# A change to a kernel

A Trainium2 kernel in Tile. Each change is traced through the code before it is run; then its result is given, and at the end why.

## The inputs

From the reference program:

~~~python
D_MODEL = 2048
BATCH = 1
SEQ = 256
DEPTH = 1
HEAD_DIM = 128
N_HEADS_SB = 8
N_HEADS_DSA = 8
N_IDX_HEADS = 16
IDX_DIM = 64
TOPK_MAX = 256
D_FF = 5632
CONV_WIDTH = 3
N_BUCKETS = 32
MAX_DISTANCE = 128
Q_BLOCK = 128
EPS = 1e-6
W_SB = N_HEADS_SB * HEAD_DIM
W_DSA = N_HEADS_DSA * HEAD_DIM
IN_SIZES = (W_SB, W_SB, W_SB, W_DSA, W_DSA, W_DSA,
            N_IDX_HEADS * IDX_DIM, IDX_DIM, N_IDX_HEADS, D_MODEL, D_MODEL)
P_IN = 3 * W_SB + 3 * W_DSA + N_IDX_HEADS * IDX_DIM + IDX_DIM + N_IDX_HEADS + 2 * D_MODEL
N_MIXERS = 3
GLA_HEADS = 4
GLA_DK = D_MODEL // 2
GLA_DV = D_MODEL
GLA_HK = GLA_DK // GLA_HEADS
GLA_HV = GLA_DV // GLA_HEADS
GLA_RANK = 16
GLA_TAU = 16.0
GLA_CHUNK = 64
GLA_IN = 2 * GLA_DK + 2 * GLA_DV + GLA_RANK
POOL_WINDOWS = (2, 4, 8, 16)
POOL_GROUPS = 4
POOL_GW = D_MODEL // POOL_GROUPS
DIFF_HEADS = 8
DIFF_HD = D_MODEL // DIFF_HEADS // 2
DIFF_VD = 2 * DIFF_HD
REL_BUCKETS = 32
REL_MAX_DIST = 128
N_GLA = (DEPTH + 2) // N_MIXERS
def setup_inputs(seed=0):
    out = dict(first_inputs(seed))
    for name, value in second_inputs(seed + 1).items():
        if name != "x":
            out[name + "_2"] = value
    return out
def setup_inputs(seed=0):
    import zlib
    import numpy as np
    out = dict(_drawn_inputs(seed))
    spreads = {}
    factors = {'b_ada': 3.927, 'conv_b': 8.0, 'gla_b_a_2': 3.24, 'gla_g_norm_2': 6.832}
    for name, (base, spread) in spreads.items():
        noise = np.random.default_rng([zlib.crc32(name.encode()), seed]).standard_normal(out[name].shape)
        drawn = base * np.exp(spread * noise) if base else spread * noise
        out[name] = __import__('jax').numpy.asarray(drawn.astype(out[name].dtype))
    for name, factor in factors.items():
        out[name] = (out[name] * factor).astype(out[name].dtype)
    return out
~~~

## The kernel

This version passes the check below.

~~~python
from collections import deque
from contextlib import ExitStack
import numpy as np
import concourse.bass as bass
import concourse.tile as tile
from concourse import mybir
from concourse._compat import with_exitstack
F32 = mybir.dt.float32
F32R = mybir.dt.float32r
I32 = mybir.dt.int32
AF = mybir.ActivationFunctionType
ALU = mybir.AluOpType
P = 128
S = 256
D = 2048
KD = D // P
FF = 5632
KF = FF // P
NH = 8
NIX = 16
TOPK = 64
EPS = 1e-6
NEG = -1e30
QSCALE = 128.0 ** -0.5
N_SLOTS = 65
LEVELS = (128, 64, 32, 16, 8, 4, 2, 1)
class Core:
    def __init__(self, ctx, tc, ap):
        self.tc, self.nc, self.ap = tc, tc.nc, ap
        self.wp = ctx.enter_context(tc.tile_pool(name="wp", bufs=3))
        self.cp = ctx.enter_context(tc.tile_pool(name="cp", bufs=1))
        self.sp = ctx.enter_context(tc.tile_pool(name="sp", bufs=3))
        self.ar = ctx.enter_context(tc.tile_pool(name="ar", bufs=1))
        self.dp = ctx.enter_context(tc.tile_pool(name="dp", bufs=1, space=bass.MemoryType.DRAM))
        self.ps = ctx.enter_context(tc.tile_pool(name="ps", bufs=4, space=bass.MemoryType.PSUM))
        self.slots = deque(range(N_SLOTS))
        self.held = {}
        self.bg = deque()
        self.modq = deque()
        self.colq = deque()
        self.rate = self.credit = 0.0
        self.mark = None
        self.dso, self.sbo = [None] * NH, [None] * NH
    def alloc(self, dt=F32):
        i = self.slots.popleft()
        t = self.ar.tile([P, 512], dt, name=f"slot{i}", tag=f"slot{i}", bufs=1)
        self.held[id(t)] = (i, t)
        return t
    def big(self, dt=F32):
        return self.ar.tile([P, 2048], dt, name="big", tag="big", bufs=1)
    def free(self, *ts):
        for t in ts:
            self.slots.append(self.held.pop(id(t))[0])
    def scr(self, n):
        if n <= S:
            return self.sp.tile([P, S], F32, name="t1", tag="t1", bufs=6)
        return self.sp.tile([P, 512], F32, name="t2", tag="t2", bufs=4)[:, :n]
    def acc(self):
        return self.ps.tile([P, 2, S], F32, name="acc", tag="acc", bufs=4)
    def misc(self):
        return self.ps.tile([P, 512], F32, name="misc", tag="misc", bufs=4)
    def pump(self, n=1):
        for _ in range(n):
            if self.bg:
                self.bg.popleft()()
    def drain(self):
        while self.bg:
            self.bg.popleft()()
    def raw(self):
        return self.wp.tile([P, 1024], F32, name="raw", tag="raw", bufs=4)
    def weights(self, src, n):
        nc = self.nc
        with self.tc.high_priority(offset=120):
            raw = self.raw()
            nc.sync.dma_start(raw[:, :n], src)
            hi = self.wp.tile([P, 1024], F32R, name="hi", tag="hi", bufs=4)
            lo = self.wp.tile([P, 1024], F32R, name="lo", tag="lo", bufs=4)
            self.mark = nc.scalar.copy(hi[:, :n], raw[:, :n])
            nc.vector.tensor_sub(lo[:, :n], raw[:, :n], hi[:, :n])
        self.credit += self.rate
        if self.credit >= 1.0:
            self.credit -= 1.0
            self.mod_step()
        return hi, lo
    def tile_mm(self, acc, hi, lo, x, j, first, last):
        def wide(start, stop):
            self.nc.tensor.matmul(acc, hi, x, start=start, stop=stop, skip_group_check=True)
        def narrow(stop):
            self.nc.tensor.matmul(acc[:, 1], lo, x[:, 0], start=False, stop=stop, skip_group_check=True)
        if j % 4 < 2 or first:
            wide(first, False)
            narrow(last)
        else:
            narrow(False)
            wide(False, last)
    def dense_b(self, src, kt, hs, evac, pump=0):
        acc = self.acc()
        k = 0
        while k < kt:
            kn = min(8, kt - k)
            hi, lo = self.weights(src[:, k * P:(k + kn) * P], kn * P)
            for j in range(kn):
                w = slice(j * P, (j + 1) * P)
                self.tile_mm(acc, hi[:, w], lo[:, w], hs[k + j], j, k + j == 0, k + j == kt - 1)
            k += kn
            self.pump(pump)
        evac(acc)
    def mm3(self, out, hi, lo, x, first, last):
        nc = self.nc
        mm = dict(skip_group_check=True)
        nc.tensor.matmul(out, hi, x[:, 0], start=first, stop=False, **mm)
        nc.tensor.matmul(out, hi, x[:, 1], start=False, stop=False, **mm)
        nc.tensor.matmul(out, lo, x[:, 0], start=False, stop=last, **mm)
    def dense_3(self, src, kt, hs, evac, pump=0):
        acc = self.acc()[:, 0]
        for k in range(0, kt, 8):
            hi, lo = self.weights(src[:, k * P:(k + 8) * P], 1024)
            for j in range(8):
                w = slice(j * P, (j + 1) * P)
                self.mm3(acc, hi[:, w], lo[:, w], hs[k + j], k + j == 0, k + j == kt - 1)
            self.pump(pump)
        evac(acc)
    def dense_wide(self, src, kt, hs, evacs, pump=0):
        nc = self.nc
        nn = len(evacs)
        kn = 8 // nn
        accs = [self.acc() for _ in evacs]
        for k0 in range(0, kt, kn):
            hi, lo = self.weights(src[:, k0 * nn * P:(k0 + kn) * nn * P], 1024)
            for j in range(8):
                k, acc = k0 + j // nn, accs[j % nn]
                w = slice(j * P, (j + 1) * P)
                self.tile_mm(acc, hi[:, w], lo[:, w], hs[k], j, k == 0, k == kt - 1)
            self.pump(pump)
        for acc, evac in zip(accs, evacs):
            evac(acc)
    def dense_a(self, src, hs, evac, pump=0):
        nc = self.nc
        a2 = (self.acc(), self.acc())
        for kp in range(KD // 2):
            hi, lo = self.weights(src[:, kp * 1024:(kp + 1) * 1024], 1024)
            for j in range(2):
                k = 2 * kp + j
                w = slice(j * 512, (j + 1) * 512)
                for t in range(2):
                    tt = slice(t * P, (t + 1) * P)
                    o = a2[t].rearrange("p a b -> p (a b)")
                    nc.tensor.matmul(o, hs[k][:, 0, tt], hi[:, w], start=(k == 0), stop=False)
                    nc.tensor.matmul(o, hs[k][:, 0, tt], lo[:, w], start=False, stop=False)
                    nc.tensor.matmul(o, hs[k][:, 1, tt], hi[:, w], start=False, stop=(k == KD - 1))
            if kp % 2:
                self.pump(pump)
        for t in range(2):
            evac(t, a2[t].rearrange("p a b -> p (a b)"))
    def evac_sum(self, out, acc, r=None, scale=1.0):
        nc = self.nc
        t = self.scr(256)
        nc.scalar.copy(t, acc[:, 1])
        nc.vector.tensor_add(out, acc[:, 0], t)
        if r is not None:
            nc.vector.scalar_tensor_tensor(out, out, scale, r, op0=ALU.mult, op1=ALU.mult)
    def put_split(self, dst, src):
        nc = self.nc
        nc.scalar.copy(dst[:, :S], src)
        nc.vector.tensor_sub(dst[:, S:], src, dst[:, :S])
    @staticmethod
    def hl(slot):
        return slot.rearrange("p (a b) -> p a b", a=2)
    def mod_fetch(self, offset=120):
        if not self.modq:
            return
        ci, j = self.modq.popleft()
        with self.tc.high_priority(offset=offset):
            col = self.wp.tile([P, D], F32, name="col", tag="col", bufs=2)
            self.nc.sync.dma_start(col, self.ap["w_ada"][ci * KD + j])
        self.colq.append((ci, j, col))
    def mod_reduce(self):
        ci, j, col = self.colq.popleft()
        n = ci * KD + j
        self.nc.vector.tensor_tensor_reduce(out=col, in0=col, in1=self.c_act, scale=1.0,
                                            scalar=self.vec["b_ada"][:, n:n + 1], op0=ALU.mult, op1=ALU.add,
                                            accum_out=self.mod[ci][:, j:j + 1])
        return ci, j
    def mod_step(self):
        self.mod_fetch()
        if self.colq and (len(self.colq) > 1 or not self.modq):
            self.mod_reduce()
    def stat_begin(self, two=False):
        self.st = self.alloc()
        self.st_two, self.st_n = two, 0
    def stat_add(self, x, k, g=None):
        nc = self.nc
        w = 512 if self.st_two else S
        self.sq = dst = self.st if self.st_n == 0 else self.scr(w)
        nc.scalar.activation(dst[:, :S], x, AF.Square)
        if self.st_two:
            nc.scalar.activation(dst[:, S:], x, AF.Square, scale=g[:, k:k + 1])
        if 0 < self.st_n < KD - 1:
            nc.vector.tensor_add(self.st[:, :w], self.st[:, :w], dst[:, :w])
        self.st_n += 1
        if self.st_n == KD - 2 and self.mark is not None:
            with self.tc.issue_after(self.mark.ins):
                nc.scalar.activation(self.warm, self.eps, AF.Sqrt)
    def rstd(self, out, ms, dim):
        nc = self.nc
        nc.scalar.activation(out, ms, AF.Sqrt, bias=self.eps, scale=1.0 / dim)
        nc.vector.reciprocal(out, out)
    def spread(self, out, col):
        nc = self.nc
        m = self.misc()
        dg = self.scr(256)
        for t in range(2):
            c = slice(t * P, (t + 1) * P)
            nc.vector.tensor_scalar_mul(dg[:, c], self.ident, col[:, t:t + 1])
        nc.tensor.matmul(m[:, :S], self.ones, dg, start=True, stop=True)
        nc.scalar.copy(out, m[:, :S])
    def keep_warm(self, n):
        m = self.misc()
        for _ in range(n):
            self.nc.tensor.matmul(m[:, :P], self.ones, self.ones, start=True, stop=True)
    def token_sums(self, out, parts):
        for i, st in enumerate(parts):
            self.nc.tensor.matmul(out, self.ones, st, start=(i == 0), stop=(i == len(parts) - 1))
    def stat_end(self):
        nc = self.nc
        m = self.misc()
        self.rs = self.alloc()
        r1, r2 = self.rs[:, :S], self.rs[:, S:]
        if not self.st_two:
            self.token_sums(m[:, :S], (self.st[:, :S], self.sq[:, :S]))
            self.keep_warm(20)
            self.free(self.st)
            self.rstd(r1, m[:, :S], D)
            return r1
        for i, st in enumerate((self.st, self.sq)):
            for q in range(4):
                nc.tensor.matmul(m[:, q:q + 1], st[:, q * P:(q + 1) * P], self.ones[:, 0:1],
                                 start=(i == 0 and q == 0), stop=(i == 1 and q == 3), skip_group_check=True)
        self.free(self.st)
        self.rt = self.sp.tile([P, 4], F32, name="rt", tag="rt", bufs=2)
        rt = self.rt
        self.rstd(rt[:, :2], m[:, :2], D)
        nc.vector.tensor_mul(rt[:, 2:4], rt[:, :2], rt[:, :2])
        nc.vector.tensor_mul(rt[:, 2:4], rt[:, 2:4], m[:, 2:4])
        self.rstd(rt[:, 2:4], rt[:, 2:4], D)
        nc.vector.tensor_mul(rt[:, 2:4], rt[:, 2:4], rt[:, :2])
        self.spread(r2, rt[:, 2:4])
        self.spread(r1, rt[:, :2])
        return r1, r2
    def h_mod(self, x, k, rstd, g, sh):
        nc = self.nc
        u = self.scr(256)
        gc, sc = g[:, k:k + 1], sh[:, k:k + 1]
        nc.vector.scalar_tensor_tensor(u, x, gc, rstd, op0=ALU.mult, op1=ALU.mult)
        s = self.alloc(F32R)
        nc.scalar.activation(s[:, :S], u, AF.Identity, bias=sc)
        nc.vector.scalar_tensor_tensor(s[:, S:], u, sc, s[:, :S], op0=ALU.add, op1=ALU.subtract)
        return s
    def h_scaled(self, x, gc):
        nc = self.nc
        s = self.alloc(F32R)
        nc.scalar.activation(s[:, :S], x, AF.Copy, scale=gc)
        nc.vector.scalar_tensor_tensor(s[:, S:], x, gc, s[:, :S], op0=ALU.mult, op1=ALU.subtract)
        return s
    def setup(self):
        nc, ap = self.nc, self.ap
        self.ones = self.cp.tile([P, P], F32, name="ones")
        nc.vector.memset(self.ones, 1.0)
        self.eps = self.cp.tile([P, 1], F32, name="eps")
        nc.vector.memset(self.eps, EPS)
        self.warm = self.cp.tile([P, 1], F32, name="warm")
        self.mod = [self.cp.tile([P, KD], F32, name=f"mod{i}") for i in range(6)]
        self.c_act = self.big()
        nc.scalar.preload_act_table_set("silu_and_others")
        with self.tc.high_priority(offset=2000):
            nc.sync.dma_start(self.c_act[0:1, :], ap["c"])
        self.vec = {}
        off = 0
        self.vt = self.cp.tile([P, sum(w for _, w in VECS)], F32, name="vecs")
        for n, w in VECS:
            self.vec[n] = self.vt[:, off:off + w]
            off += w
    def load_consts(self):
        nc, ap = self.nc, self.ap
        cst = self.cp.tile([P, 512], F32, name="cst")
        nc.sync.dma_start(cst, ap["cst"])
        self.ident, self.tri, self.u2, self.ut = cst[:, :128], cst[:, 128:256], cst[:, 256:512], cst[:, 256:384]
    def rel_bias(self):
        nc, ap = self.nc, self.ap
        oh = self.alloc()
        nc.sync.dma_start(oh[:32, :383], ap["onehot"])
        rb = self.cp.tile([32, NH], F32, name="rb")
        nc.sync.dma_start(rb, ap["rel_bias"])
        RP = P // NH
        g = self.dp.tile([P, NH, 383], F32, name="skew")
        rows_of = g.rearrange("p c q -> (p c q)")
        self.bias = [self.alloc() for _ in range(4)]
        def rows():
            rep = self.scr(256)[:, :P]
            nc.vector.tensor_copy(rep[:32, :].rearrange("p (h r) -> p h r", h=NH),
                                  rb.unsqueeze(2).broadcast_to([32, NH, RP]))
            m = self.misc()
            nc.tensor.matmul(m[:, :383], rep[:32, :], oh[:32, :383], start=True, stop=True)
            e = self.scr(384)
            nc.scalar.copy(e[:, :383], m[:, :383])
            nc.sync.dma_start(g, e[:, :383].unsqueeze(1).broadcast_to([P, NH, 383]))
            self.free(oh)
        def head(h):
            at = h * P * 383 + 127
            src = rows_of[at:at + P * 382].rearrange("(p q) -> p q", q=382)[:, :S]
            nc.sync.dma_start(self.bias[h // 2][:, (h % 2) * S:(h % 2 + 1) * S], src)
        return [rows] + [lambda h=h: head(h) for h in range(NH)]
    def ix_prepare(self, kw, qix):
        nc = self.nc
        self.qix, self.kw = qix, kw
        self.kdup = self.alloc()
        nc.sync.dma_start(self.kdup[64:128, :S], kw[0:64, :S])
        m = self.misc()
        self.wix = self.cp.tile([P, 2, NIX], F32, name="wix")
        for t in range(2):
            nc.tensor.transpose(m[:, t * P:(t + 1) * P], kw[:, t * P:(t + 1) * P], self.ident)
        nc.scalar.mul(self.wix, m[:, :256].rearrange("p (a b) -> p a b", a=2)[:, :, 64:64 + NIX], NIX ** -0.5)
        self.score = self.alloc()
    def ix_head(self, h):
        nc = self.nc
        lo = (h % 2) * 64
        pr = slice(lo, lo + 64)
        q = self.qix[h // 4][pr, ((h // 2) % 2) * S:((h // 2) % 2 + 1) * S]
        k = self.kdup[pr, :S] if lo else self.kw[pr, :S]
        m = self.misc()
        nc.tensor.matmul(m[:, :256], q[:, P:], k, start=True, stop=True)
        nc.tensor.matmul(m[:, 256:384], q[:, :P], k[:, :P], start=True, stop=True)
        r = self.scr(384)
        nc.scalar.activation(r, m[:, :384], AF.Relu, scale=64 ** -0.5)
        for t, c in ((1, slice(0, 256)), (0, slice(256, 384))):
            w = self.wix[:, t, h:h + 1]
            if h == 0:
                nc.vector.tensor_scalar_mul(self.score[:, c], r[:, c], w)
            else:
                nc.vector.scalar_tensor_tensor(self.score[:, c], r[:, c], w, self.score[:, c], op0=ALU.mult,
                                               op1=ALU.add)
    def ix_fill(self):
        self.nc.vector.tensor_add(self.score[:, :384], self.score[:, :384], self.cneg[:, :384])
        self.free(*self.qix, self.kw, self.kdup)
    def ix_round(self, i):
        nc = self.nc
        for c in (slice(0, 256), slice(256, 384)):
            m8 = self.sp.tile([P, 8], F32, name="m8", tag="m8", bufs=4)
            nc.vector.max(m8, self.score[:, c])
            nc.vector.match_replace(self.score[:, c], m8, self.score[:, c], -3e38)
    def ix_select(self):
        nc = self.nc
        nc.vector.tensor_scalar(self.score[:, :384], self.score[:, :384], -2e38, NEG, op0=ALU.is_gt, op1=ALU.mult)
        nc.vector.tensor_add(self.score[:, :384], self.score[:, :384], self.cneg[:, :384])
        self.free(self.cneg)
    def ds_head(self, h):
        nc = self.nc
        qk = self.dsqk[h]
        q, k = qk[:, :S], qk[:, S:]
        st = {}
        def logits():
            m = self.misc()
            nc.tensor.matmul(m[:, :256], q[:, P:], k, start=True, stop=True)
            nc.tensor.matmul(m[:, 256:384], q[:, :P], k[:, :P], start=True, stop=True)
            b = self.bias[h // 2][:, (h % 2) * S:(h % 2 + 1) * S]
            comb = self.scr(384)
            nc.vector.tensor_add(comb[:, :256], b, self.score[:, :256])
            nc.vector.tensor_add(comb[:, 256:], b[:, P:], self.score[:, 256:384])
            mx = self.sp.tile([P, 4], F32, name="mx", tag="mx", bufs=4)
            lg = self.scr(384)
            for i, c in enumerate((slice(0, 256), slice(256, 384))):
                nc.vector.tensor_tensor_reduce(out=lg[:, c], in0=m[:, c], in1=comb[:, c], scale=1.0, scalar=-3e38,
                                               op0=ALU.add, op1=ALU.max, accum_out=mx[:, i:i + 1])
            nc.vector.tensor_scalar_mul(mx[:, 0:2], mx[:, 0:2], -1.0)
            for i, c in enumerate((slice(0, 256), slice(256, 384))):
                nc.scalar.activation(lg[:, c], lg[:, c], AF.Exp, bias=mx[:, i:i + 1], accum_out=mx[:, 2 + i:3 + i])
            nc.vector.reciprocal(mx[:, 2:4], mx[:, 2:4])
            for i, c in enumerate((slice(0, 256), slice(256, 384))):
                nc.scalar.activation(lg[:, c], lg[:, c], AF.Copy, scale=mx[:, 2 + i:3 + i])
            st["p"] = lg
        def apply():
            lg = st["p"]
            m = self.misc()
            nc.tensor.transpose(m[:, 0:128], lg[:, 256:384], self.ident)
            nc.tensor.transpose(m[:, 128:256], lg[:, 0:128], self.ident)
            nc.tensor.transpose(m[:, 256:384], lg[:, 128:256], self.ident)
            pt = self.scr(384)
            nc.scalar.copy(pt, m[:, :384])
            o = self.misc()
            c = slice((h % 4) * P, (h % 4 + 1) * P)
            nc.tensor.matmul(o[:, :256], self.dsv[h // 4][0][:, c], pt[:, :256], start=True, stop=False,
                             skip_group_check=True)
            nc.tensor.matmul(o[:, 128:256], self.dsv[h // 4][1][:, c], pt[:, 256:384], start=False, stop=True,
                             skip_group_check=True)
            self.free(qk)
            self.dso[h] = self.alloc(F32R)
            self.put_split(self.dso[h], o[:, :S])
        return [logits, apply]
    def sb_group(self, heads):
        nc = self.nc
        st = {}
        def scores(h):
            q, k = self.sbqk[h][:, :S], self.sbqk[h][:, S:]
            m = self.misc()
            nc.tensor.matmul(m[:, :256], k[:, :P], q, start=True, stop=False, skip_group_check=True)
            nc.tensor.matmul(m[:, 256:384], k[:, P:], q[:, P:], start=False, stop=False, skip_group_check=True)
            e = self.scr(384)
            nc.scalar.activation(e, m[:, :384], AF.Abs)
            nc.scalar.activation(e, e, AF.Exp, scale=-1.0)
            st[h] = [m, e]
        def keep(h):
            m, e = st[h]
            nc.scalar.activation(e, e, AF.Ln, bias=1.0)
            nc.vector.scalar_tensor_tensor(e, m[:, :384], 0.0, e, op0=ALU.max, op1=ALU.add)
            nc.vector.tensor_mul(e, e, self.sbm[:, :384])
        def total(h):
            m, e = st[h]
            mm = dict(start=False, skip_group_check=True)
            nc.tensor.matmul(m[:, :256], self.tri, e[:, :256], stop=False, **mm)
            nc.tensor.matmul(m[:, 128:256], self.ones, e[:, 256:384], stop=False, **mm)
            nc.tensor.matmul(m[:, 256:384], self.tri, e[:, 256:384], stop=True, **mm)
            nc.vector.tensor_add(e, m[:, :384], self.sbneg[:, :384])
            nc.scalar.activation(e, e, AF.Exp)
        def apply(h):
            m, e = st[h]
            o = self.misc()
            c = slice((h % 4) * P, (h % 4 + 1) * P)
            nc.tensor.matmul(o[:, :256], self.sbv[h // 4][0][:, c], e[:, :256], start=True, stop=False,
                             skip_group_check=True)
            nc.tensor.matmul(o[:, 128:256], self.sbv[h // 4][1][:, c], e[:, 256:384], start=False, stop=True,
                             skip_group_check=True)
            self.free(self.sbqk[h])
            self.sbo[h] = self.alloc(F32R)
            self.put_split(self.sbo[h], o[:, :S])
        return [lambda f=f, h=h: f(h) for f in (scores, keep, total, apply) for h in heads]
    def mixer(self):
        nc, ap = self.nc, self.ap
        self.setup()
        xs = [self.alloc() for _ in range(KD // 2)]
        xv = [xs[k // 2][:, (k % 2) * S:(k % 2 + 1) * S] for k in range(KD)]
        sh1, g1 = self.mod[0], self.mod[1]
        self.modq.extend((ci, k) for k in range(KD) for ci in (1, 0))
        with self.tc.high_priority(offset=2000):
            for k in range(KD // 2):
                nc.sync.dma_start(xs[k], ap["x"][k])
            self.mod_fetch(0)
            nc.sync.dma_start(self.vt, ap["vecs"])
            self.mod_fetch(0)
        sq = [self.alloc() for _ in xs]
        for j, x in enumerate(xs):
            nc.scalar.activation(sq[j], x, AF.Square)
            if j:
                nc.vector.tensor_add(sq[0], sq[0], sq[j])
            if j % 2 == 0:
                c = slice(j * 256, j * 256 + 512)
                m = self.misc()
                nc.tensor.matmul(m, self.ones[0:1, :], self.c_act[0:1, c], start=True, stop=True)
                nc.scalar.activation(self.c_act[:, c], m, AF.Silu)
        m = self.misc()
        self.token_sums(m[:, :S], (sq[0][:, :S], sq[0][:, S:]))
        self.keep_warm(12)
        self.free(*sq)
        self.rs = self.alloc()
        r = self.rs[:, :S]
        kw = self.alloc()
        qix = [self.alloc() for _ in range(4)]
        self.dsqk = [self.alloc() for _ in range(NH)]
        self.sbqk = [self.alloc() for _ in range(NH)]
        dst = [(kw[:, :S], 1.0)] + [(qix[j // 2][:, (j % 2) * S:(j % 2 + 1) * S], 1.0) for j in range(8)]
        for qk in (self.dsqk, self.sbqk):
            for h in range(NH):
                dst += [(qk[h][:, :S], QSCALE), (qk[h][:, S:], 1.0)]
        gates = [self.alloc() for _ in range(7)]
        dst += [(g[:, S:], 1.0) for g in gates]
        hss, hs = [], []
        def column():
            ci, k = self.mod_reduce()
            if ci:
                nc.vector.scalar_tensor_tensor(g1[:, k:k + 1], g1[:, k:k + 1], 1.0, self.vec["g_mix"][:, k:k + 1],
                                               op0=ALU.add, op1=ALU.mult)
                return
            hss.append(self.h_mod(xv[k], k, r, g1, sh1))
            hs.append(self.hl(hss[-1]))
        def batch(b, k0, k1):
            banks = [self.acc().rearrange("p a b -> p (a b)") for _ in range(4)] + [self.misc() for _ in range(4)]
            for k in range(k0, k1):
                while len(hss) <= k:
                    column()
                for half in range(2):
                    hi, lo = self.weights(ap["w_in_k"][b, k, :, half * 1024:(half + 1) * 1024], 1024)
                    for j in range(8):
                        n = half * 8 + j
                        w = slice(j * P, (j + 1) * P)
                        self.mm3(banks[n // 2][:, (n % 2) * S:(n % 2 + 1) * S], hi[:, w], lo[:, w], hs[k],
                                 k == k0 and n % 2 == 0, k == k1 - 1)
                    for _ in range((0, 2)[half] if b == k == 0 else 1 if k == 0 else half):
                        while len(self.colq) > 1:
                            column()
                        if len(hss) < KD:
                            self.mod_fetch()
            for n in range(KD):
                o, sc = dst[b * KD + n]
                a = banks[n // 2][:, (n % 2) * S:(n % 2 + 1) * S]
                if k0 == 0:
                    nc.scalar.mul(o, a, sc)
                else:
                    nc.vector.scalar_tensor_tensor(o, a, sc, o, op0=ALU.mult, op1=ALU.add)
        column()
        self.rstd(r, m[:, :S], D)
        for k0, k1 in ((0, 2), (2, 7)):
            for b in range(3):
                batch(b, k0, k1)
        batch(0, 7, KD)
        with self.tc.issue_after(self.mark.ins):
            nc.scalar.preload_act_table_set("natural_log_exp_and_others")
        self.load_consts()
        self.rate = 0.25
        self.modq.extend((ci, j) for ci in (2, 4, 3, 5) for j in range(KD))
        batch(1, 7, KD)
        batch(2, 7, KD)
        self.free(self.rs, *xs)
        n_b = [0]
        def nxt():
            n_b[0] += 1
            return ap["w_in_b"][n_b[0] - 1]
        def to(o, sc=1.0):
            return lambda a: nc.scalar.mul(o, a, sc)
        self.cneg = self.alloc()
        nc.sync.dma_start(self.cneg[:, :384], ap["masks"][0])
        self.bg.append(lambda: self.ix_prepare(kw, qix))
        self.bg.extend([lambda h=h: self.ix_head(h) for h in range(NIX)])
        self.bg.append(self.ix_fill)
        self.bg.extend([lambda i=i: self.ix_round(i) for i in range(TOPK // 8)])
        self.bg.append(self.ix_select)
        self.bg.extend(self.rel_bias())
        def values(i0, pump):
            out = []
            for g in range(2):
                v = [self.alloc(), self.alloc()]
                self.dense_a(ap["w_in_a"][i0 + g], hs, lambda t, a: nc.scalar.copy(v[t], a), pump)
                out.append(v)
            return out
        self.rate = 0.2
        self.dsv = values(0, 2)
        parts = [self.ds_head(h) for h in range(NH)]
        self.bg.extend((parts[0][0], parts[1][0], lambda: None, lambda: None, parts[0][1]))
        for h in range(1, NH):
            if h + 1 < NH:
                self.bg.append(parts[h + 1][0])
            self.bg.append(parts[h][1])
        self.sbm, self.sbneg = self.alloc(), self.alloc()
        nc.sync.dma_start(self.sbm[:, :384], ap["masks"][1])
        nc.sync.dma_start(self.sbneg[:, :384], ap["masks"][2])
        self.sbv = values(2, 2)
        for g in range(4):
            self.bg.extend(self.sb_group((2 * g, 2 * g + 1)))
        gates += [self.alloc() for _ in range(9)]
        for n in range(7, 2 * KD):
            o = gates[n % KD][:, S:] if n < KD else gates[n % KD][:, :S]
            self.rate = 0.15 if n < 14 else 0.38
            self.dense_b(nxt(), KD, hs, lambda a: self.evac_sum(o, a), 2 if n >= 28 else 1)
        self.rate = 0.33
        self.drain()
        for v in self.dsv + self.sbv:
            self.free(*v)
        self.free(self.score, *self.bias, self.sbm, self.sbneg, *hss)
        osb = [self.hl(s) for s in self.sbo]
        ods = [self.hl(s) for s in self.dso]
        for n in range(KD):
            g = gates[n][:, S:]
            def gated(a):
                with self.tc.issue_after(self.mark.ins):
                    nc.scalar.activation(g, g, AF.Tanh, scale=0.5)
                self.evac_sum(u, a)
                nc.vector.scalar_tensor_tensor(g, g, 1.0, u, op0=ALU.add, op1=ALU.mult)
            u = self.scr(256)
            self.dense_b(ap["w_o_dsa"][n], NH, ods, gated)
        self.rate = 0.25
        ms = []
        for n in range(KD):
            g, g2 = gates[n][:, :S], gates[n][:, S:]
            def merge(a):
                with self.tc.issue_after(self.mark.ins):
                    nc.scalar.activation(g, g, AF.Tanh, scale=0.5)
                self.evac_sum(u, a)
                nc.vector.scalar_tensor_tensor(g, g, 1.0, u, op0=ALU.add, op1=ALU.mult)
                nc.vector.tensor_add(g, g, g2)
                ms.append(self.h_scaled(g, 0.5))
            u = self.scr(256)
            self.dense_b(ap["w_o_sb"][n], NH, osb, merge)
            self.free(gates[n])
        self.free(*self.sbo, *self.dso)
        xs = [self.alloc() for _ in range(KD // 2)]
        xv = [xs[k // 2][:, (k % 2) * S:(k % 2 + 1) * S] for k in range(KD)]
        for k in range(KD // 2):
            nc.sync.dma_start(xs[k], ap["x"][k])
        self.stat_begin()
        mh = [self.hl(s) for s in ms]
        for n in range(KD):
            if n == 0:
                def first(i, a):
                    self.residual(xv, i, a, self.mod[2])
                    self.stat_add(xv[i], i)
                self.dense_wide(ap["w_out_k"], KD, mh, [lambda a, i=i: first(i, a) for i in range(2)])
            if n < 2:
                continue
            if n < KD - 1:
                self.dense_b(ap["w_out"][n - 2], KD, mh, lambda a: self.residual(xv, n, a, self.mod[2]))
                self.stat_add(xv[n], n)
                continue
            def last(a):
                with self.tc.high_priority(offset=600):
                    nc.vector.scalar_tensor_tensor(xv[n], a, self.mod[2][:, n:n + 1], xv[n], op0=ALU.mult,
                                                   op1=ALU.add)
                    self.stat_add(xv[n], n)
            self.dense_3(ap["w_out"][n - 2], KD, mh, last)
        self.free(*ms)
        return xs, xv
    def residual(self, xv, n, acc, g=None):
        nc = self.nc
        t = self.scr(256)
        if g is None:
            nc.scalar.copy(t, acc[:, 1])
            nc.vector.tensor_add(xv[n], xv[n], acc[:, 0])
        else:
            gc = g[:, n:n + 1]
            nc.scalar.activation(t, acc[:, 1], AF.Copy, scale=gc)
            nc.vector.scalar_tensor_tensor(xv[n], acc[:, 0], gc, xv[n], op0=ALU.mult, op1=ALU.add)
        nc.vector.tensor_add(xv[n], xv[n], t)
    def hidden(self, j):
        if j < KF - 4:
            return self.alloc(F32R)
        i = j - (KF - 4)
        if i == 0:
            self.tail = self.big(F32R)
        return self.tail[:, i * 512:(i + 1) * 512]
    def ffn(self, xs, xv):
        nc, ap = self.nc, self.ap
        while len(self.modq) >= KD:
            self.mod_step()
        self.rate = KD / (4.0 * (KF - 6))
        sh2, g2, gt2 = self.mod[3], self.mod[4], self.mod[5]
        nc.vector.scalar_tensor_tensor(g2, g2, 1.0, self.vec["g_ffn"], op0=ALU.add, op1=ALU.mult)
        r = self.stat_end()
        hss = [self.h_mod(xv[k], k, r, g2, sh2) for k in range(KD)]
        self.free(self.rs)
        hs = [self.hl(s) for s in hss]
        cw, cb = self.vec["conv_w"], self.vec["conv_b"]
        hid = []
        def unit(j):
            t = self.scr(512)
            a, y = t[:, :S], t[:, S:]
            def gate(acc):
                self.evac_sum(a, acc)
                nc.vector.tensor_scalar(y, a, cw[:, 2 * KF + j:2 * KF + j + 1], cb[:, j:j + 1], op0=ALU.mult,
                                        op1=ALU.add)
                for d in (1, 2):
                    w = cw[:, (2 - d) * KF + j:(2 - d) * KF + j + 1]
                    nc.vector.scalar_tensor_tensor(y[:, d:], a[:, :S - d], w, y[:, d:], op0=ALU.mult, op1=ALU.add)
                nc.scalar.activation(y, y, AF.Silu)
            def up(acc):
                self.evac_sum(a, acc)
                nc.vector.tensor_mul(a, a, y)
                s = self.hidden(j)
                self.put_split(s, a)
                hid.append(s)
            return [gate, up]
        self.dense_wide(ap["w_gu1_k"], KD, hs, unit(0) + unit(1))
        for j in range(2, KF):
            for i, ev in enumerate(unit(j)):
                self.dense_b(ap["w_gu1"][2 * (j - 2) + i], KD, hs, ev)
        self.free(*hss)
        hh = [self.hl(s) for s in hid]
        gf, gn = self.vec["g_final"], self.vec["norm_g"]
        g3 = self.cp.tile([P, KD], F32, name="g3")
        nc.vector.tensor_mul(g3, gf, gn[:, :KD])
        self.stat_begin(two=True)
        self.hss = []
        for n in range(KD):
            self.dense_b(ap["w_down"][n], KF, hh, lambda a: self.residual(xv, n, a, gt2))
            self.hss.append(self.h_scaled(xv[n], g3[:, n:n + 1]))
            self.stat_add(xv[n], n, gf)
        self.free(*hid[:KF - 4])
    def gla(self, xs, xv):
        nc, ap = self.nc, self.ap
        r1, r = self.stat_end()
        gf = self.vec["g_final"]
        rt = self.rt
        hss = self.hss
        hs = [self.hl(s) for s in hss]
        wb = ap["gla_b"]
        alr = self.alloc()
        def alr_out(a):
            self.evac_sum(alr[:, :S], a, r)
            nc.vector.memset(alr[32:33, :S], 1.0)
            for k in range(KD):
                nc.vector.scalar_tensor_tensor(xv[k], xv[k], gf[:, k:k + 1], r1, op0=ALU.mult, op1=ALU.mult)
        self.dense_b(wb[0], KD, hs, alr_out)
        wa2 = [self.alloc(), self.alloc()]
        for i in range(2):
            nc.sync.dma_start(wa2[i][:33], ap["gla_a2"][:, i * 512:(i + 1) * 512])
        la = [[self.alloc(), self.alloc()] for _ in range(2)]
        bt = [self.alloc() for _ in range(4)]
        qs = [self.alloc() for _ in range(4)]
        ks = [self.alloc() for _ in range(4)]
        hold = []
        def decay_abs(i, t):
            m = self.misc()
            nc.tensor.matmul(m, alr[:33, t * P:(t + 1) * P], wa2[i][:33], start=True, stop=True)
            e = la[i][t]
            nc.scalar.activation(e, m, AF.Abs)
            nc.scalar.activation(e, e, AF.Exp, scale=-1.0)
            hold.append((m, e))
        def decay_log():
            for m, e in hold:
                nc.scalar.activation(e, e, AF.Ln, bias=1.0)
                nc.vector.scalar_tensor_tensor(e, m, 0.0, e, op0=ALU.min, op1=ALU.subtract)
            self.free(alr, *wa2)
        def cums(h):
            m = self.misc()
            for d in range(2):
                o = m[:, d * S:(d + 1) * S]
                i, c = h // 2, slice((h % 2) * 256 + d * P, (h % 2) * 256 + (d + 1) * P)
                nc.tensor.matmul(o, la[i][0][:, c], self.u2, start=(d == 0), stop=False, skip_group_check=True)
                nc.tensor.matmul(o[:, P:], la[i][1][:, c], self.ut, start=False, stop=(d == 1),
                                 skip_group_check=True)
            nc.scalar.mul(bt[h], m, 1.0 / 16.0)
        self.bg.extend([lambda i=i, t=t: decay_abs(i, t) for i in range(2) for t in range(2)])
        self.bg.append(decay_log)
        self.bg.extend([lambda h=h: cums(h) for h in range(4)])
        gm = self.cp.tile([P, 7 * 64], I32, name="gm")
        nc.sync.dma_start(gm, ap["gla_masks"])
        kts = [self.alloc() for _ in range(4)]
        for s in kts:
            nc.vector.memset(s, 0.0)
        att = [self.alloc() for _ in range(4)]
        cnt = [0]
        def diag(h):
            m = self.misc()
            for i in range(2):
                for d in range(2):
                    c = slice(d * S + i * P, d * S + (i + 1) * P)
                    nc.tensor.matmul(m[:, i * P:(i + 1) * P], ks[h][:, c], qs[h][:, c],
                                     start=(i == 0 and d == 0), stop=(i == 1 and d == 1), skip_group_check=True)
            for i in range(2):
                nc.vector.tensor_mul(att[h][:, 2 * i * P:(2 * i + 1) * P], m[:, i * P:(i + 1) * P], self.ident)
        def level(h, li):
            sz = LEVELS[li]
            nb = 512 // (2 * sz)
            def vw(s):
                return s.rearrange("p (n two m) -> p n two m", two=2, m=sz)
            b4, q4, k4 = vw(bt[h]), vw(qs[h]), vw(ks[h])
            kt = kts[cnt[0] % 4]
            cnt[0] += 1
            ref = b4[:, :, 0, sz - 1:sz].broadcast_to([P, nb, sz])
            dq, dk = self.scr(256), self.scr(256)
            dq3, dk3 = (x.rearrange("p (n m) -> p n m", m=sz) for x in (dq, dk))
            nc.vector.tensor_sub(dq3, b4[:, :, 1, :], ref)
            nc.vector.tensor_sub(dk3, ref, b4[:, :, 0, :])
            nc.scalar.activation(dq, dq, AF.Exp)
            nc.scalar.activation(dk, dk, AF.Exp)
            nc.vector.tensor_mul(dq3, dq3, q4[:, :, 1, :])
            nc.vector.tensor_mul(vw(kt)[:, :, 0, :], dk3, k4[:, :, 0, :])
            m = self.misc()
            if sz == 128:
                for d in range(2):
                    nc.tensor.matmul(m[:, :P], kt[:, d * S:d * S + P], dq[:, d * P:(d + 1) * P], start=(d == 0),
                                     stop=(d == 1))
                nc.scalar.copy(att[h][:, P:2 * P], m[:, :P])
                return
            for i in range(2):
                for d in range(2):
                    nc.tensor.matmul(m[:, i * 64:(i + 1) * 64], kt[:, d * S + i * P:d * S + (i + 1) * P],
                                     dq[:, d * P + i * 64:d * P + (i + 1) * 64], start=(i == 0 and d == 0),
                                     stop=(i == 1 and d == 1), skip_group_check=True)
            mk = gm[:, (li - 1) * 64:li * 64].rearrange("p (n m) -> p n m", m=sz)
            for i in range(2):
                o = att[h][:, 2 * i * P:(2 * i + 1) * P].rearrange("p (n two m) -> p n two m", two=2, m=sz)[:, :, 1, :]
                nc.vector.copy_predicated(o, mk, m[:, i * 64:(i + 1) * 64].rearrange("p (n m) -> p n m", m=sz))
        for h in range(4):
            for d in range(2):
                c = slice(d * S, (d + 1) * S)
                self.dense_b(wb[1 + 4 * h + d], KD, hs, lambda a: self.evac_sum(qs[h][:, c], a, r, 1.0 / 16.0), 1)
            for d in range(2):
                c = slice(d * S, (d + 1) * S)
                self.dense_b(wb[3 + 4 * h + d], KD, hs, lambda a: self.evac_sum(ks[h][:, c], a, r), 1)
            if h == 0:
                self.drain()
                self.free(*la[0], *la[1])
            self.bg.append(lambda h=h: diag(h))
            self.bg.extend([lambda h=h, li=li: level(h, li) for li in range(len(LEVELS))])
        vs = []
        for g in range(4):
            v = [self.alloc(), self.alloc()]
            self.dense_a(ap["gla_v"][g], hs,
                         lambda t, a: nc.scalar.activation(v[t], a, AF.Copy, scale=rt[:, 2 + t:3 + t]), 1)
            vs.append(v)
        self.drain()
        self.free(*qs, *ks, *bt, *kts)
        gno = self.cp.tile([P, 4], F32, name="gno")
        nc.vector.tensor_scalar_mul(gno, self.vec["gla_g"], 0.5)
        on = [self.alloc() for _ in range(8)]
        def out_head(h):
            ms = [self.misc(), self.misc()]
            sq = [self.scr(512), self.scr(512)]
            for v in range(4):
                o = ms[v // 2][:, (v % 2) * S:(v % 2 + 1) * S]
                c = slice(v * P, (v + 1) * P)
                nc.tensor.matmul(o, vs[h][0][:, c], att[h][:, :256], start=(v % 2 == 0), stop=False,
                                 skip_group_check=True)
                nc.tensor.matmul(o[:, P:], vs[h][1][:, c], att[h][:, 256:384], start=False, stop=(v % 2 == 1),
                                 skip_group_check=True)
            for i in range(2):
                nc.scalar.activation(sq[i], ms[i], AF.Square)
            nc.vector.tensor_add(sq[0], sq[0], sq[1])
            nc.vector.tensor_add(sq[0][:, :S], sq[0][:, :S], sq[0][:, S:])
            m = self.misc()
            for t in range(2):
                nc.tensor.matmul(m[:, t:t + 1], sq[0][:, t * P:(t + 1) * P], self.ones[:, 0:1], start=(t == 0),
                                 stop=(t == 1), skip_group_check=True)
            ro = self.sp.tile([P, 2], F32, name="ro", tag="ro", bufs=2)
            self.rstd(ro, m[:, :2], 512)
            rs = self.scr(256)
            self.spread(rs, ro)
            for v in range(4):
                o = ms[v // 2][:, (v % 2) * S:(v % 2 + 1) * S]
                n = 4 * h + v
                nc.vector.scalar_tensor_tensor(on[n // 2][:, (n % 2) * S:(n % 2 + 1) * S], o, gno[:, v:v + 1], rs,
                                               op0=ALU.mult, op1=ALU.mult)
        self.bg.extend([lambda h=h: out_head(h) for h in range(4)])
        oss = []
        def silu(u, a):
            t = self.scr(256)
            self.evac_sum(u, a, r)
            nc.scalar.activation(t, u, AF.Tanh, scale=0.5)
            nc.vector.scalar_tensor_tensor(u, t, 1.0, u, op0=ALU.add, op1=ALU.mult)
        def gated(n, u):
            nc.vector.tensor_mul(u, u, on[n // 2][:, (n % 2) * S:(n % 2 + 1) * S])
            s = self.alloc(F32R)
            self.put_split(s, u)
            oss.append(s)
        def both(n, a):
            u = self.scr(256)
            silu(u, a)
            gated(n, u)
        early = [self.alloc(), self.alloc()]
        ev = [early[n // 2][:, (n % 2) * S:(n % 2 + 1) * S] for n in range(4)]
        for n in range(4):
            self.dense_b(wb[17 + n], KD, hs, lambda a: silu(ev[n], a), 1)
        self.drain()
        for n in range(4):
            gated(n, ev[n])
        self.free(*early)
        for n in range(4, KD):
            self.dense_b(wb[17 + n], KD, hs, lambda a: both(n, a))
        self.free(*on, *att, *hss, self.rs)
        for v in vs:
            self.free(*v)
        oh = [self.hl(s) for s in oss]
        self.stat_begin()
        self.hss = []
        gn = self.vec["norm_g"]
        for n in range(KD):
            self.dense_b(ap["gla_w_out"][n], KD, oh, lambda a: self.residual(xv, n, a))
            self.hss.append(self.h_scaled(xv[n], gn[:, KD + n:KD + n + 1]))
            self.stat_add(xv[n], n)
        self.free(*oss)
    def swiglu(self, xs, xv):
        nc, ap = self.nc, self.ap
        r = self.stat_end()
        hss = self.hss
        hs = [self.hl(s) for s in hss]
        hid = []
        for j in range(KF):
            a_ = self.scr(512)
            a, y = a_[:, :S], a_[:, S:]
            def gate(acc):
                self.evac_sum(y, acc, r)
                nc.scalar.activation(y, y, AF.Silu)
                nc.vector.tensor_mul(y, y, r)
            self.dense_b(ap["w_gu"][2 * j], KD, hs, gate)
            def up(acc):
                self.evac_sum(a, acc)
                nc.vector.tensor_mul(a, a, y)
                s = self.hidden(j)
                self.put_split(s, a)
                hid.append(s)
            self.dense_b(ap["w_gu"][2 * j + 1], KD, hs, up)
        self.free(*hss, self.rs)
        hh = [self.hl(s) for s in hid]
        for n in range(KD):
            def out(a):
                self.residual(xv, n, a)
                nc.sync.dma_start(ap["out"][n], xv[n])
            self.dense_b(ap["w_dn"][n], KF, hh, out)
        self.free(*hid[:KF - 4])
VECS = [("b_ada", 6 * KD), ("g_mix", KD), ("g_ffn", KD), ("g_final", KD), ("norm_g", 2 * KD), ("conv_w", 3 * KF),
        ("conv_b", KF), ("gla_g", 4)]
@with_exitstack
def tile_blocks(ctx: ExitStack, tc: tile.TileContext, ap):
    core = Core(ctx, tc, ap)
    xs, xv = core.mixer()
    core.ffn(xs, xv)
    core.gla(xs, xv)
    core.swiglu(xs, xv)
def _btiles(w):
    k, n = w.shape
    return np.ascontiguousarray(w.reshape(k // P, P, n // P, P).transpose(2, 1, 0, 3)).reshape(n // P, P, k)
def _wide(w):
    k, n = w.shape
    return np.ascontiguousarray(w.reshape(k // P, P, n).transpose(1, 0, 2)).reshape(P, -1)
def _atiles(w):
    k, n = w.shape
    return np.ascontiguousarray(w.reshape(k // P, P, n // 512, 512).transpose(2, 1, 0, 3)).reshape(n // 512, P, -1)
def _cols(v):
    v = np.asarray(v, np.float32).reshape(-1)
    return v.reshape(-1, P).T
def _bucket(n):
    n = np.maximum(n, 0)
    nf = np.maximum(n, 1).astype(np.float32)
    large = 16 + (np.log(nf / np.float32(16)) / np.float32(np.log(8.0)) * np.float32(16)).astype(np.int32)
    return np.where(n < 16, n, np.minimum(large, 31))
def _constants():
    i = np.arange(P)
    f = np.float32
    eye = np.eye(P, dtype=f)
    tri = (i[:, None] >= i[None, :]).astype(f)
    upper = (i[:, None] <= i[None, :]).astype(f)
    ones = np.ones((P, P), f)
    zero = np.zeros((P, P), f)
    cst = np.concatenate([eye, tri, upper, ones], 1)
    later = np.where(i[None, :] > i[:, None], f(NEG), f(0))
    strict = (i[:, None] < i[None, :]).astype(f)
    masks = np.stack([
        np.concatenate([zero, later, later], 1),
        np.concatenate([-strict, -ones, -strict], 1),
        np.concatenate([np.where(strict > 0, f(0), f(NEG)), zero, np.where(strict > 0, f(0), f(NEG))], 1),
    ]).astype(f)
    onehot = (_bucket(255 - np.arange(383))[None, :] == np.arange(32)[:, None]).astype(f)
    gm = []
    for m in LEVELS[1:]:
        c = np.arange(64) // m
        gm.append(((i[:, None] // (2 * m) == c[None, :]) & ((i[:, None] // m) % 2 == 0)).astype(np.int32))
    return cst, masks, onehot, np.ascontiguousarray(np.concatenate(gm, 1))
def _layout(q):
    f = {k: np.asarray(v) for k, v in q.items()}
    w = f["w_in"][0]
    cut = np.cumsum([0, 1024, 1024, 1024, 1024, 1024, 1024, 1024, 64, 16, 2048, 2048])
    q_sb, k_sb, v_sb, q_ds, k_ds, v_ds, q_ix, k_ix, w_ix, g_sb, g_ds = (w[:, a:b] for a, b in zip(cut[:-1], cut[1:]))
    pad = np.zeros((D, 48), np.float32)
    def pairs(a, b):
        return np.stack([a.reshape(D, -1, P), b.reshape(D, -1, P)], 2).reshape(D, -1)
    def heads(a, b, m):
        return np.stack([a.reshape(D, -1, m), b.reshape(D, -1, m)], 2).reshape(D, -1)
    cst, masks, onehot, gm = _constants()
    wi = np.concatenate([k_ix, w_ix, pad, q_ix, pairs(q_ds, k_ds), pairs(q_sb, k_sb), g_ds, g_sb], 1)
    gu1 = pairs(f["w_gate"][0], f["w_up"][0])
    vecs = {"b_ada": f["b_ada"][0], "g_mix": f["g_mix"][0], "g_ffn": f["g_ffn"][0], "g_final": f["g_final"],
            "norm_g": f["norm_g_2"][0], "conv_w": f["conv_w"][0], "conv_b": f["conv_b"][0],
            "gla_g": f["gla_g_norm_2"][0]}
    gw = f["gla_w_in_2"][0]
    gq, gk, gv, gr, ga = gw[:, :1024], gw[:, 1024:2048], gw[:, 2048:4096], gw[:, 4096:6144], gw[:, 6144:]
    a2 = np.zeros((33, 1024), np.float32)
    a2[:16], a2[32] = f["gla_w_a2_2"][0], f["gla_b_a_2"][0]
    gu = f["ffn_w_gu_2"][0]
    return {
        "x": np.ascontiguousarray(f["x"][0].T).reshape(KD // 2, 2, P, S).transpose(0, 2, 1, 3).reshape(KD // 2, P, 2 * S),
        "c": f["c"],
        "cst": cst, "masks": masks, "onehot": onehot, "gla_masks": gm,
        "rel_bias": f["rel_bias"],
        "vecs": np.ascontiguousarray(np.concatenate([_cols(vecs[n]) for n, _ in VECS], 1)),
        "w_ada": np.ascontiguousarray(f["w_ada"][0].T).reshape(96, P, D),
        "w_in_k": np.ascontiguousarray(wi[:, :6144].reshape(KD, P, 3, 2048).transpose(2, 0, 1, 3)),
        "w_in_b": _btiles(wi[:, 6144:]),
        "w_in_a": _atiles(np.concatenate([v_ds, v_sb], 1)),
        "w_o_sb": _btiles(f["w_o_sb"][0]), "w_o_dsa": _btiles(f["w_o_dsa"][0]), "w_out_k": _wide(f["w_out"][0][:, :256]),
        "w_out": _btiles(f["w_out"][0][:, 256:]),
        "w_gu1_k": _wide(gu1[:, :512]),
        "w_gu1": _btiles(gu1[:, 512:]), "w_down": _btiles(f["w_down"][0]),
        "gla_b": _btiles(np.concatenate([ga, np.zeros((D, 112), np.float32), heads(gq, gk, 256), gr], 1)),
        "gla_v": _atiles(gv), "gla_a2": a2, "gla_w_out": _btiles(f["gla_w_out_2"][0]),
        "w_gu": _btiles(pairs(gu[:, :FF], gu[:, FF:])), "w_dn": _btiles(f["ffn_w_down_2"][0]),
    }
def kernel(**inputs):
    import concourse.bacc as bacc
    from concourse.bass_utils import run_bass_kernel_spmd
    lay = _layout(inputs)
    nc = bacc.Bacc("TRN2", target_bir_lowering=False, num_devices=1, dynamic_dma_scratch_size=1024)
    arrays, ap = {}, {}
    for n, a in lay.items():
        a = np.ascontiguousarray(a)
        arrays["in_" + n] = a
        ap[n] = nc.dram_tensor("in_" + n, a.shape, mybir.dt.from_np(a.dtype), kind="ExternalInput").ap()
    ap["out"] = nc.dram_tensor("out_y", (KD, P, S), F32, kind="ExternalOutput").ap()
    with tile.TileContext(nc) as tc:
        tile_blocks(tc, ap)
    r = run_bass_kernel_spmd(nc, [arrays], core_ids=[0])
    y = np.asarray(r.results[0]["out_y"]).reshape(D, S)
    return np.ascontiguousarray(y.T).reshape(1, S, D)
~~~

## The check

Each version is built for the chip and then run in the instruction-level simulator with its race detector on. The run must end, and the outputs must be finite and agree with the reference within bounds. A version can fail by a data race, a semaphore race, a deadlock, NaN or inf, wrong values, a read of memory that it has not written, or a refusal by the build. The simulator fills memory that was never written with NaN and refuses most reads of bytes that still belong to an earlier tile. Tile gives a tile its slot at its first write; tiles of one tag take their slots in the order in which the code first writes them, while other ready work may be reordered; a deadlock over slots is found when the kernel is built.

## Change 1, to the kernel above

~~~diff
--- before.py
+++ after.py
@@ -396,6 +396,9 @@
             self.dso[h] = self.alloc(F32R)
             self.put_split(self.dso[h], o[:, :S])
         return [logits, apply]
+    @staticmethod
+    def blocks(t):
+        return t.rearrange("p (a b) -> p a b", a=2)[:, :, :P]
     def sb_group(self, heads):
         nc = self.nc
         st = {}
@@ -404,12 +407,14 @@
             m = self.misc()
             nc.tensor.matmul(m[:, :256], k[:, :P], q, start=True, stop=False, skip_group_check=True)
             nc.tensor.matmul(m[:, 256:384], k[:, P:], q[:, P:], start=False, stop=False, skip_group_check=True)
-            e = self.scr(384)
+            f = self.scr(512)
+            e = f[:, :384]
             nc.scalar.activation(e, m[:, :384], AF.Abs)
             nc.scalar.activation(e, e, AF.Exp, scale=-1.0)
-            st[h] = [m, e]
+            st[h] = [m, f]
         def keep(h):
-            m, e = st[h]
+            m, f = st[h]
+            e = f[:, :384]
             nc.scalar.activation(e, e, AF.Ln, bias=1.0)
             nc.vector.scalar_tensor_tensor(e, m[:, :384], 0.0, e, op0=ALU.max, op1=ALU.add)
             nc.vector.tensor_mul(e, e, self.sbm[:, :384])
@@ -419,8 +424,10 @@
             nc.tensor.matmul(m[:, :256], self.tri, e[:, :256], stop=False, **mm)
             nc.tensor.matmul(m[:, 128:256], self.ones, e[:, 256:384], stop=False, **mm)
             nc.tensor.matmul(m[:, 256:384], self.tri, e[:, 256:384], stop=True, **mm)
-            nc.vector.tensor_add(e, m[:, :384], self.sbneg[:, :384])
-            nc.scalar.activation(e, e, AF.Exp)
+            nc.scalar.activation(e[:, P:2 * P], m[:, P:2 * P], AF.Exp)
+            b = self.blocks(e)
+            nc.vector.tensor_add(b, self.blocks(m), self.blocks(self.sbneg))
+            nc.scalar.activation(b, b, AF.Exp)
         def apply(h):
             m, e = st[h]
             o = self.misc()
@@ -530,9 +537,11 @@
         self.bg.append(lambda: self.ix_prepare(kw, qix))
         self.bg.extend([lambda h=h: self.ix_head(h) for h in range(NIX)])
         self.bg.append(self.ix_fill)
+        bias = self.rel_bias()
+        self.bg.append(bias[0])
         self.bg.extend([lambda i=i: self.ix_round(i) for i in range(TOPK // 8)])
         self.bg.append(self.ix_select)
-        self.bg.extend(self.rel_bias())
+        self.bg.extend(bias[1:])
         def values(i0, pump):
             out = []
             for g in range(2):
@@ -557,9 +566,9 @@
         gates += [self.alloc() for _ in range(9)]
         for n in range(7, 2 * KD):
             o = gates[n % KD][:, S:] if n < KD else gates[n % KD][:, :S]
-            self.rate = 0.15 if n < 14 else 0.38
+            self.rate = 0.15 if n < 14 else 0.38 if n < 24 else 0.1
             self.dense_b(nxt(), KD, hs, lambda a: self.evac_sum(o, a), 2 if n >= 28 else 1)
-        self.rate = 0.33
+        self.rate = 0.5
         self.drain()
         for v in self.dsv + self.sbv:
             self.free(*v)
~~~

### Trace

1. The diff in order.
   - `blocks(t)`: a new view of a 512-column operand, [P,2,128].
   - `scores`: takes `f = self.scr(512)` (tag t2) and stores `[m, f]`; `e` is the first 384 columns.
   - `keep`: unpacks `f` and slices it to 384.
   - `total`: one add and one Exp become a ScalarE Exp on PSUM columns 128:256, then a strided add and Exp on the other two blocks.
   - `bias = self.rel_bias()`: `rows` is queued before the eight `ix_round` entries, the heads after `ix_select`.
   - Rates: 0.1 for n of 24 to 31, then 0.5 in place of 0.33. These move `mod_step` calls (tag col, `modq`, `colq`).

2. Shapes of `blocks`. With a=2 over 512 columns, b is 256, so `[:, :, :P]` names columns 0:128 and 256:384. In `total`, `m, e = st[h]` gives `e` = `f`, 512 wide, not 384. A 384-wide `e` would have split at 192 and been wrong; `st[h] = [m, f]` excludes that. `m` is a [P,512] misc tile and `sbneg` a [P,512] slot. All three split alike.

3. Unwritten bytes? Columns 384:512 of `f` are never written, nor are those of `sbneg`, whose DMA fills `[:, :384]`. The view ends at 384. `apply` reads `e[:, :256]` and `e[:, 256:384]`. Nothing touches the last 128 columns.

4. Does dropping the add on the middle block change values? The third mask is `[where(strict, 0, NEG), zero, where(strict, 0, NEG)]`, so its columns 128:256 are exactly zero. The middle block holds keys 0..127 against queries 128..255, all allowed. Exp(m) there equals Exp(m + 0). The outer blocks still receive their masks.

5. Order around the new Exp. The matmuls of `total` read `e[:, :256]` and `e[:, 256:384]`, then ScalarE overwrites `e[:, P:2*P]`. That is a write after read across engines on one tile, which Tile tracks and fences. The Exp must also follow the second matmul, which accumulates `ones` into `m[:, 128:256]`; its in-place PSUM dependency is tracked too. `apply` reads all of `e[:, :256]`, so it depends on both the middle Exp and the block Exp.

6. Could ScalarE reading `m[:, 128:256]` collide with VectorE reading the outer blocks of that bank? The Trainium skill's PSUM page says two engines reading one bank and quadrant at once do raise a collision. Both accesses go through one PSUM tile, and Tile serializes any same-bank pair of two engines within a tensor. The pair is ordered.

7. Operand legality. The add has one PSUM input and one SBUF input, and the skill's limit of one PSUM tensor input is kept. Partitions come from dim 0; the later steps are 256 and 1 inside the row. Input and output are fp32, so no low-precision write arises. `rearrange` is applied to tiles and to slices elsewhere in the same ways (`acc().rearrange`, `dq.rearrange`).

8. Tag t2. `scr(384)` and `scr(512)` both take one [P,512] tile of tag t2 with four buffers. A group of two heads holds two, as before. The comprehension's `f=f` has its own scope, so the new local `f` inside `scores` does not shadow it.

9. The moved `rows`. `rel_bias()` is called while the queue is being built; no queued function has run in either version, so `oh` and the four bias slots are taken in the same order. In queue positions: prepare 1, heads 2-17, fill 18, rows 19, rounds 20-27, select 28, bias heads from 29. Formerly select was 27 and rows 28. `oh` is freed nine positions earlier and `cneg` one later, so the free count is never lower. Does `ix_round` or `ix_select` need anything of `rows`? They touch only `score`, `m8` and `cneg`. `head(h)` still follows `rows` in code, and the DRAM tile `g` carries the dependency of its DMA read upon the DMA write.

10. Slot identity. The deque now returns `oh`'s slot before `cneg`'s. Each is freed after its last use in code order: the matmul in `rows` for `oh`, the add in `ix_select` for `cneg`. A later tile in either slot is written first after those. No backward wait forms.

11. Rates, counting credit from 0.25. Batches 1 and 2 make 36 weight calls: 9. The two `values` make 32 at 0.2: 6.4, total 15.4. n of 7..13: 14 calls at 0.15, total 17.5. n of 14..23: 20 at 0.38, total 25.1. n of 24..31: 16 at 0.1, total 26.7. Before the change this point was 31.18. `w_o_dsa`, one call each: 16 at 0.5, total 34.7. `w_o_sb`: 16 at 0.25, total 38.7. `w_out_k` four and `w_out` 28 calls: total 46.7.

12. Is `mod[2]` complete before the first residual of `w_out`? It is the first 16 entries, reduced one behind the fetch, so 17 steps are needed. At that point about 39 have run. Closed with a wide margin.

13. `mod[4]` and `mod[3]`. 46 entries are fetched, so `modq` has 18 left. `while len(self.modq) >= KD` runs three steps down to 15: 49 fetched, 48 reduced. These cover ci 2, 4 and 3 before `g2` is read. Formerly about one step ran. Three successive fetches in a two-buffer col tag: each waits for a reduce already issued in code, which waits only on an older DMA. No cycle.

14. `mod[5]`. 15 fetches and one last reduce need 16 steps. The rate is 16/152 = 0.105 with about 0.7 credit carried. Through j = 39 there are 8 + 38·4 = 160 calls: 16.8 + 0.7, so 17 steps. The last read of `c_act` thus precedes `self.tail = self.big(F32R)` at j = 40, and `gt2` is complete before `w_down`. Extra steps find both queues empty and do nothing.

15. Weighing. No fault was found. The riskiest new access is ScalarE's read of the middle of `m` beside VectorE's read of the same bank; Tile's same-bank ordering closes it. The values rest on `zero` as the middle of the third mask and on `st[h] = [m, f]`. The modulation schedule is caught by the `while` in `ffn`. The forecast is that this version passes.

Verdict before the run: it passes the check (chance of passing: 95 in 100).

### Result

The version passed the check. It also gave the right result on a Trainium2 chip.

## Why change 1 passed

A near version produced NaN or inf:

~~~text
NonfiniteError: dt.float32@misc_5121_set+128:[[512, 128], [1, 128]]_acted has 704 nonfinite elements, 4.296875%
~~~

From that version to this one:

~~~diff
--- before.py
+++ after.py
@@ -418,6 +418,5 @@
             nc.scalar.activation(e, e, AF.Ln, bias=1.0)
             nc.vector.scalar_tensor_tensor(e, m[:, :384], 0.0, e, op0=ALU.max, op1=ALU.add)
-            b = self.blocks(f)
-            nc.vector.tensor_mul(b, b, self.blocks(self.sbm))
+            nc.vector.tensor_mul(e, e, self.sbm[:, :384])
         def total(h):
             m, e = st[h]
~~~

The easy place to break is the middle block, columns 128:256, where the masks differ. `_constants` builds the multiply mask as `[-strict, -ones, -strict]` and the additive mask as one whose middle is `zero`. So `total` may skip the add there: `nc.scalar.activation(e[:, P:2 * P], m[:, P:2 * P], AF.Exp)` gives what adding zero gave. `keep` may not skip its multiply, because `-ones` carries the sign that turns the softplus terms into decay. This version keeps `nc.vector.tensor_mul(e, e, self.sbm[:, :384])` over all 384 columns.

The near version multiplied only `self.blocks(f)`, which is 0:128 and 256:384. Its middle block stayed nonnegative, and the `self.tri` matmul into `m[:, :256]` then added up to 128 such terms to each middle logit instead of subtracting them. Some logits likely passed the fp32 range of Exp. The message fits: `misc_...+128:[[512, 128], [1, 128]]_acted` is a 128 by 128 activation result starting at column 128, and 704 of 16384 elements is the printed 4.296875%. The deciding rule, that the multiply mask is `-ones` and not one in the middle, comes from the code. The message gives the place, not the sign error. The near version on a chip is not run.

The trace in hindsight. Step 4 decided it: the third mask's middle is `zero`, so the skipped add changes nothing. The recount agrees: 26.7 credit after n of 31, 46.7 before `ffn`, then three steps to 49 fetched and 48 reduced, and 17 steps by j of 39 against 16 needed. The trace never examined the sign that `self.sbm` gives the middle block, the fact the near version exposes; it rested on equality with the earlier Exp. Its named riskiest access, ScalarE and VectorE on one bank, was not what broke nearby. The pass, in the simulator and on the chip, settles the strided views and the changed rates for these inputs.

To carry over. When a masked operation is narrowed to some blocks, look up the skipped block's mask value for that operation: a zero may be dropped from an add, but a minus one may not be dropped from a multiply.
